# A change to a kernel

A Trainium2 kernel in raw Bass. Each change is traced through the code before it is run; then its result is given, and at the end why.

## The inputs

From the reference program:

~~~python
D_MODEL = 1024
BATCH = 1
SEQ = 256
DEPTH = 2
N_A_LAYERS = DEPTH // 2
N_B_LAYERS = DEPTH - N_A_LAYERS
D_FF = ((8 * D_MODEL // 3) + 127) // 128 * 128
CONV_WIDTH = 31
HEAD_DIM = 128
N_HEADS = D_MODEL // HEAD_DIM
MOBA_BLOCK = 256
MOBA_TOPK = 3
Q_CHUNK = 32
RMS_EPS = 1e-6
LN_EPS = 1e-5
MACARON_WEIGHT = 0.5
NEG_INF = -1e30
GRID_W = 64
NORM_EPS = 1e-6
NA_HEADS = 8
NA_HEAD_DIM = 64
NA_WIDTH = NA_HEADS * NA_HEAD_DIM
NA_KH_MAX = 8
NA_KW = 16
SSD_D_INNER = D_MODEL
SSD_HEAD_DIM = 64
SSD_HEADS = SSD_D_INNER // SSD_HEAD_DIM
SSD_GROUPS = 4
SSD_STATE = 128
SSD_CONV = 4
SSD_CHUNK = 128
SSD_CONV_DIM = SSD_D_INNER + 2 * SSD_GROUPS * SSD_STATE
DT_MIN = 0.001
DT_MAX = 0.1
EVEN_SPLITS = [NA_WIDTH, 2 * NA_WIDTH, 3 * NA_WIDTH,
               3 * NA_WIDTH + SSD_D_INNER,
               3 * NA_WIDTH + SSD_D_INNER + SSD_CONV_DIM]
EVEN_IN_WIDTH = 3 * NA_WIDTH + SSD_D_INNER + SSD_CONV_DIM + 2 * SSD_HEADS
EVEN_MIX_WIDTH = NA_WIDTH + SSD_D_INNER
def setup_inputs(seed=0):
    out = dict(first_inputs(seed))
    for name, value in second_inputs(seed + 1).items():
        if name != "x":
            out[name + "_2"] = value
    return out
def setup_inputs(seed=0):
    import zlib
    import numpy as np
    out = dict(_drawn_inputs(seed))
    spreads = {}
    factors = {'ffn_norm_post': 3.133,
     'kv_norm': 3.862,
     'even_mix_norm_2': 4.556,
     'na_q_norm_2': 8.0,
     'na_k_norm_2': 8.0,
     'na_rel_bias_2': 8.0,
     'ssd_conv_b_2': 8.0,
     'ssd_D_2': 200.0,
     'ssd_out_norm_2': 6.736,
     'odd_mix_norm_2': 8.0,
     'gqa_q_norm_2': 8.0,
     'gqa_k_norm_2': 8.0,
     'ffn_norm_2': 5.234}
    for name, (base, spread) in spreads.items():
        noise = np.random.default_rng([zlib.crc32(name.encode()), seed]).standard_normal(out[name].shape)
        drawn = base * np.exp(spread * noise) if base else spread * noise
        out[name] = __import__('jax').numpy.asarray(drawn.astype(out[name].dtype))
    for name, factor in factors.items():
        out[name] = (out[name] * factor).astype(out[name].dtype)
    return out
~~~

## The kernel

This version passes the check below. Parts that the changes do not touch are left out, as marked.

~~~python
from contextlib import ExitStack
import numpy as np
import concourse.bass as bass
from concourse import mybir
F32 = mybir.dt.float32
F32R = mybir.dt.float32r
ACT = mybir.ActivationFunctionType
ALU = mybir.AluOpType
AX = mybir.AxisListType
D = 1024
# ... lines 11 to 16 stand in the diff
WINDOW = 160
NF = WINDOW // 2
BIG = 1.0e33
NEG = -1.0e30
GAINS = (["pre00", "post00", "mixpre0", "mixpost0", "pre01", "post01", "pre10", "post10",
# ... lines 22 to 33 left out
N_COLS = _layout(COLS, [("cw", 64), ("cb", 16), ("wdt", 256), ("lng", 8), ("lnb", 8)])
DFT = {"main": 0, "tail": WINDOW, "taps": 2 * WINDOW, "back": 3 * WINDOW}
N_DFT = 3 * WINDOW + 256
def fourier():
# ... lines 38 to 42 left out
    there(DFT["main"], np.arange(128) + TAPS - 1, slice(0, 128))
    there(DFT["tail"], np.arange(TAPS - 1), slice(128 - TAPS + 1, 128))
    there(DFT["taps"], TAPS - 1 - np.arange(TAPS), slice(0, TAPS))
# ... lines 46 to 82 left out
def pack_stream(i):
    out = []
    def cols(w, spans):
# ... lines 86 to 88 left out
    def rows(w, r0):
        out.append(w[r0:r0 + 256].reshape(2, 128, 1024).transpose(1, 0, 2).reshape(128, 2048))
    def ffn(wgu, wd):
        for j in range(NJ):
            cols(wgu, [(256 * j, 256 * j + 256), (FF + 256 * j, FF + 256 * j + 256)])
# ... lines 94 to 98 left out
    for j in range(4):
        cols(i["conv_w_in"][0], [(256 * j, 256 * j + 256), (1024 + 256 * j, 1280 + 256 * j)])
# ... lines 101 to 104 left out
    for j in (2, 3, 0, 1):
        cols(i["w_kv"], [(512 * j, 512 * j + 512)])
    for j in range(2):
        cols(i["attn_w_q"][0], [(512 * j, 512 * j + 512)])
# ... lines 109 to 112 left out
    for c in (1536, 2048, 3584, 4096, 2560, 3072, 0, 512, 1024):
        cols(we, [(c, c + 512)])
# ... lines 115 to 117 left out
    for j in (2, 0, 1):
        cols(i["odd_w_qkv_2"][0], [(512 * j, 512 * j + 512)])
# ... lines 120 to 168 left out
class Steps:
    def __init__(self, sem):
        self.sem, self.n, self.at = sem, 0, {}
    def __call__(self, *step, by=1):
        self.n += by
        assert self.at.setdefault(step, self.n) == self.n, step
        return self.sem, by
# ... lines 176 to 180 left out
class Waits:
    def __init__(self, engine):
        self.engine, self.seen = engine, {}
    def wait_ge(self, steps, *step):
        if isinstance(self.engine, Silent):
            return
        n = steps.at[step]
        if self.seen.get(steps, 0) < n:
            self.engine.wait_ge(steps.sem, n)
            self.seen[steps] = n
# ... lines 191 to 195 left out
def build(nc, x_in, w_in, rows_in, small_in, cols_in, bias_in, taps_in, rpb_in, cst_in, out):
    ctx = ExitStack()
    with ctx:
        def sb(name, shape, dt=F32, stack=ctx):
            return stack.enter_context(nc.sbuf_tensor(name, shape, dt))
        every = []
        def steps(name):
            every.append(Steps(ctx.enter_context(nc.semaphore("s_" + name))))
            return every[-1]
        ps = ctx.enter_context(nc.psum_tensor("ps", [128, 4096], F32))
        def bank(b, n=1):
            return ps[:, 512 * b:512 * (b + n)]
        with ExitStack() as same:
            raw = sb("raw", [128, RAW, 2048], F32, same)
        wl = sb("wl", [128, RAW, 2048], F32R)
        wh = sb("wh", [128, RING, 2048], F32R)
# ... lines 212 to 218 left out
        cols = sb("cols", [128, N_COLS])
        small = sb("small", [128, N_SMALL])
        st = sb("st", [128, 512])
        mhalf = sb("mhalf", [128, 8])
        ones2 = sb("ones2", [2, 128], F32R)
        stats = {}
        def stat(name, n=1):
            if name not in stats:
                stats[name] = (sum(k for _, k in stats.values()), n)
            a, n = stats[name]
            assert a + n <= 512
            return st[:, a:a + n]
# ... lines 231 to 333 left out
        hi, lo, lo_pool = steps("hi"), steps("lo"), steps("lo_pool")
        multiplied = steps("multiplied")
        projected, tail = steps("projected"), steps("tail")
        flipped, turned = steps("flipped"), steps("turned")
        formed = steps("formed")
        scored, valued = steps("scored"), steps("valued")
        squared, act_hi, silu, hT_hi = steps("squared"), steps("act_hi"), steps("silu"), steps("hT_hi")
        kept, exped, copied = steps("kept"), steps("exped"), steps("copied")
        act_lo, hT_lo, scaled, added, product = steps("act_lo"), steps("hT_lo"), steps("scaled"), steps("added"), steps("product")
        peaked, weighed, convolved, roped, made = steps("peaked"), steps("weighed"), steps("convolved"), steps("roped"), steps("made")
        mean, rstd, pooled = steps("mean"), steps("rstd"), steps("pooled")
        landed = [steps(f"landed{n}") for n in range(RAW)]
        gain_in = [steps(f"gain_in{n}") for n in range(NGAIN)]
        x_in0, x_in1, ident_in, cols_in_, small_in_ = (steps(n) for n in ("x0", "x1", "ident", "cols", "small"))
        bias_in_, taps_in_, stored = [steps(f"bias{n}") for n in range(3)], steps("taps"), steps("stored")
        const_in = {n: steps("in_" + n) for n in ("dm", "win", "tri", "mask", "sel", "cs", "dft")}
        nab_in = [steps(f"nab{i}") for i in range(4)]
        ahead = {}
        def split_of(p):
            return (lo_pool, p) if (p,) in lo_pool.at else (lo, p)
        def hi_part(p, k):
            return wh[:, p % RING, :].rearrange("p (k n) -> p k n", k=k)
        def lo_part(p, k):
            return wl[:, p % RAW, :].rearrange("p (k n) -> p k n", k=k)
# ... lines 358 to 370 left out
        def gqa_root(h):
            a = 2 * (h % 8)
            return stat(("r", "qg", h // 8), 16)[:, a:a + 2]
# ... lines 374 to 392 left out
        def spectrum_of(n):
            return n // 2, slice(512 * (n % 2), 512 * (n % 2) + 512)
# ... lines 395 to 397 left out
        class Ring:
            def __init__(self, split):
                self.split, self.next = split, 0
            def room(self, done):
                return self.next < min(done + RING, N_PIECES)
# ... lines 403 to 410 left out
        def tensor_program(pe, on):
# ... lines 412 to 416 left out
            def mm(o, lhs, rhs, start, stop):
                return pe.matmul(o, lhs, rhs, start=start, stop=stop, skip_group_check=False)
            def mm3(o, lh, ll, rh, rl, start, stop):
                mm(o, lh, rh, start, False)
                mm(o, lh, rl, False, False)
                return mm(o, ll, rh, False, stop)
# ... lines 423 to 426 left out
            def project(name, p, t, b, emptied_by, act=(xTh, xTl), bias=None, mid=None):
                on.wait_ge(act_lo, name, t, 1)
                clear(b)
                emptied[b] = [emptied_by]
# ... lines 431 to 440 stand in the diff
                        m.then_inc(*multiplied(p + half))
                    elif half == 1:
                        m.then_inc(*projected(p))
                    if half == 0 and mid:
                        mid()
            def project_t(name, p, act, b0, emptied_by, mid=None):
                on.wait_ge(act_lo, name, 0, 1)
                on.wait_ge(act_lo, name, 1, 1)
                on.wait_ge(*split_of(p))
                on.wait_ge(*split_of(p + 1))
                for n in range(4):
# ... lines 452 to 456 left out
                    for kk in range(8):
                        H, L = hi_part(p + kk // 4, 4), lo_part(p + kk // 4, 4)
                        a, c = H[:, kk % 4, 128 * n:128 * n + 128], L[:, kk % 4, 128 * n:128 * n + 128]
                        mm(o, a, act[0][:, kk, :, :], kk == 0, False)
                        mm(o, c, act[0][:, kk, :, :], False, False)
                        m = mm(o, a, act[1][:, kk, :, :], False, kk == 7)
# ... lines 463 to 468 left out
            def down(stage, p, t, lhs, first, last, emptied_by, mid=None):
                on.wait_ge(*split_of(p))
# ... lines 471 to 473 left out
                for k in range(2):
                    if k and mid:
                        mid()
                    for half in range(2):
                        u = slice(512 * half, 512 * half + 512)
                        m = mm3(bank(2 * t + half), lhs(k)[0], lhs(k)[1], H[:, k, u], L[:, k, u],
# ... lines 480 to 547 left out
            def conv():
# ... lines 549 to 555 left out
                def forward(j, w):
# ... lines 557 to 560 left out
                    for part in range(2):
                        o = bank(b)[0:NF, 256 * part:256 * part + 256]
                        for kt in range(w + 1):
                            rows_of = slice(0, 128) if kt == w else slice(96, 128)
# ... lines 565 to 607 left out
                for t in range(2):
                    for q in range(4):
# ... lines 610 to 616 left out
                        on.wait_ge(*split_of(p))
# ... lines 618 to 705 left out
            def even():
# ... lines 707 to 746 left out
                def decays(u):
# ... lines 748 to 756 left out
                    for r in range(2):
                        g = 64 * r + 32 * l
                        mm(bank(2 + r), ev.trir[g:g + 32, 4, :], spread(ev.selr[g:g + 32, 4 * q:4 * q + 4], 2, 128), False, True).then_inc(*formed("decay", u, r))
# ... lines 760 to 913 left out
            def odd():
# ... lines 915 to 931 left out
                def q_quarter(t, n):
                    p = p0 + 4 + n // 2
                    on.wait_ge(*split_of(p))
# ... lines 935 to 945 left out
                def scores(i):
# ... lines 947 to 949 left out
                    for t in range(2):
                        for hh in range(2):
                            u = slice(64 * hh, 64 * hh + 64)
                            m = mm(bank(4 + hh)[:, 256 * t:256 * t + 256], od.qTg[u, i, 128 * t:128 * t + 128], od.kTg[u, i // 2, :], True, True)
# ... lines 954 to 965 left out
                def values(i):
                    b = gqa_out(i)
                    clear(b)
                    for kk in range(2):
                        on.wait_ge(copied, "gqa", i, kk)
                        for hh in range(2):
                            m = mm(bank(b)[64 * hh:64 * hh + 64, 0:256], od.vg[:, kk, 64 * (i // 2):64 * (i // 2) + 64],
# ... lines 973 to 975 left out
                def out(i, t, mid=None):
                    p, k = p0 + 6 + i // 2, i % 2
                    on.wait_ge(act_lo, "ogqa", i)
                    on.wait_ge(*split_of(p))
# ... lines 980 to 982 left out
                    for half in range(2):
                        if half and mid:
                            mid()
                        u = slice(512 * half, 512 * half + 512)
                        m = mm3(bank(2 * t + half), xTh[:, i, t, :], xTl[:, i, t, :], H[:, k, u], L[:, k, u], i == 0, i == 7)
# ... lines 988 to 1034 left out
                turn(7, 1)
                out(5, 0)
                values(7)
                out(6, 0)
                out(7, 0)
# ... lines 1040 to 1045 stand in the diff
            ffn("b")
            ffn("c")
            attn()
            ffn("d")
            even()
# ... lines 1051 to 1062 left out
            return (multiplied, FIRST[stage] + PIECES[stage] - 1) if t else (tail, stage)
        def filled(p, t):
            return (multiplied, p + 1) if t else (projected, p)
        def input_free(stage):
            return {"conv": (multiplied, FIRST["conv"] + 11), "attn": (multiplied, FIRST["attn"] + 15),
# ... lines 1068 to 1074 stand in the diff
                act.activation(wh[:, p % RING, :], raw[:, p % RAW, :], ACT.Copy).then_inc(*hi(p))
            ring = Ring(split)
            def norm_stat(name, stage, t):
                if stage is None:
                    on.wait_ge((x_in0, x_in1)[t])
# ... lines 1080 to 1085 left out
                act.activation(tmp[:, :] if name in LATE else xn[:, t, :], x[:, t, :], ACT.Square, accum_out=stat(("pre", name, t))).then_inc(*squared(name, t))
            def post_stat(stage, t):
# ... lines 1088 to 1090 left out
                act.activation(tmp[:, :], bank(2 * t, 2), ACT.Square, accum_out=stat(("post", stage, t))).then_inc(*squared("post", stage, t))
            def turn_in(name, t, dst=xTh, free=None):
                for b in range(2):
# ... lines 1094 to 1096 left out
                    act.activation(dst[:, 4 * b:4 * b + 4, t, :], halves(6 + b), ACT.Copy).then_inc(*act_hi(name, t, b))
# ... lines 1098 to 1104 left out
            def tables(j):
                if j == 2:
                    on.wait_ge(const_in["dft"])
                    act.activation(cv.dfh[:, :], cv.df[:, :], ACT.Copy).then_inc(*copied("dft"))
                    on.wait_ge(taps_in_)
                    act.activation(cv.th[:, :], cv.taps[:, :], ACT.Copy).then_inc(*copied("taps"))
                i = j - 2
                if i < 8:
                    on.wait_ge(bias_in_[max(0, i // 2 - 1)])
                    act.activation(cv.bhl[:, 512 * i:512 * i + 512], bias_row_of(i), ACT.Copy).then_inc(*copied("bias", i))
                n = j - 4
                if 0 <= n < 4:
# ... lines 1117 to 1119 left out
                    if part:
                        act.activation(cv.W[:, 1, u], src, ACT.Copy, scale=-1.0)
                    act.activation(cv.W[:, 2 * part, u], src, ACT.Copy).then_inc(*copied("spectra", n))
            def ffn(f, free, beside=None):
                r, name, p0 = rooms[f], ENTRY[f], FIRST[f]
                def gate(j, t):
# ... lines 1126 to 1129 left out
                    act.activation(r.sg[:, j % 2, t, :], bank(ffn_bank(j, t))[:, 0:256], ACT.Silu, scale=stat(("r", name, t))).then_inc(*silu(f, j, t))
                def turn(j, ts):
# ... lines 1132 to 1135 left out
                    u = slice(ts[0], ts[-1] + 1)
                    src = bank(b).rearrange("p (f t n) -> p f t n", f=2, t=2)[:, :, u, :]
                    act.activation(r.hTh[:, j % 2, :, u, :], src, ACT.Copy).then_inc(*hT_hi(f, j, ts[0]))
# ... lines 1139 to 1175 left out
            def conv():
# ... lines 1177 to 1182 left out
                def u_hi(j, t):
# ... lines 1184 to 1186 left out
                    act.activation(cv.uh[:, j % 2, t, :], cv.u[:, j % 2, t, :], ACT.Copy).then_inc(*act_hi("u", j, t))
                def y_hi(j, w):
# ... lines 1189 to 1191 left out
                    act.activation(cv.yh[:, w, :, :], cv.y[:, w, :, :], ACT.Copy).then_inc(*act_hi("y", j, w))
                def keep(j):
                    on.wait_ge(formed, "conv", j)
                    act.activation(cv.ya[:, :, 256 * j:256 * j + 256], halves(2 + j % 2, 2), ACT.Copy).then_inc(*copied("ya", j))
                def begin(t):
                    for b in range(2):
                        u = xn[:, t, 512 * b:512 * b + 512].rearrange("p (k n) -> p k n", k=4)
                        on.wait_ge(cols_in_)
                        on.wait_ge(flipped, "convout", t, b)
                        on.wait_ge(flipped, "mixpre0", t, 1)
                        for k in range(4):
                            c = 4 * b + k
                            g, a = COLS["lng"][0] + c, COLS["lnb"][0] + c
                            s = act.activation(u[:, k, :], bank(6 + b)[:, 128 * k:128 * k + 128], ACT.Silu, bias=cols[:, a:a + 1], scale=cols[:, g:g + 1])
# ... lines 1206 to 1208 left out
                        act.activation(xTh[:, 4 * b:4 * b + 4, t, :], u, ACT.Copy).then_inc(*act_hi("convout", t, b))
# ... lines 1210 to 1248 left out
                on.wait_ge(pooled, "mhalf")
# ... lines 1250 to 1259 left out
            def attention(tag, stage, n_pairs, M, W, oT, free, done, beside):
# ... lines 1261 to 1274 left out
                def turn(i):
                    s = i % 2
                    for kk in range(2):
# ... lines 1278 to 1281 left out
                        act.activation(r.PT[:, s, kk, :, first:256], halves(4 + kk, 2)[:, :, first:256], ACT.Copy).then_inc(*copied(tag, i, kk))
                def values(i):
# ... lines 1284 to 1286 left out
                    if M == 128:
                        act.activation(oT[:, 2 * i:2 * i + 2, :, :], bank(ob).rearrange("p (h t n) -> p h t n", h=2, t=2), ACT.Copy).then_inc(*act_hi("o" + tag, i))
                    else:
                        act.activation(oT[:, i, :, :], bank(ob)[:, 0:256].rearrange("p (t n) -> p t n", t=2), ACT.Copy).then_inc(*act_hi("o" + tag, i))
# ... lines 1291 to 1310 left out
            def attn():
                p0 = FIRST["attn"]
                def v_part(j, t):
                    on.wait_ge(*filled(p0 + 2 * j, t))
                    act.activation(at.vv[:, t, 512 * j:512 * j + 512], bank(pair_bank(j, t)), ACT.Copy).then_inc(*copied("vv", j, t))
                def heads(what, p, dst, j, b0, scale):
                    for n in range(2):
                        h = 4 * j + 2 * n
                        on.wait_ge(*(projected, p) if n == 0 else used(p))
                        act.activation(dst[:, h:h + 2, :], halves(b0 + n, 2), ACT.Copy, scale=scale).then_inc(*copied(what, j, n))
# ... lines 1321 to 1345 left out
            def even():
# ... lines 1347 to 1350 left out
                def z_part(j, t):
                    on.wait_ge(*filled(p0 + 2 * j, t))
                    act.activation(ev.zs[:, t, 512 * j:512 * j + 512], bank(pair_bank(j, t)), ACT.Silu).then_inc(*silu("z", j, t))
                def fixed():
# ... lines 1355 to 1358 left out
                    act.activation(ev.trir[:, 1:3, :], ev.act[:, 0:2, :], ACT.Copy).then_inc(*copied("masks"))
# ... lines 1360 to 1362 left out
                    act.activation(ev.winr[:, :], ev.win[:, :], ACT.Copy).then_inc(*copied("win"))
                def take(i, n):
# ... lines 1365 to 1367 left out
                    on.wait_ge(pooled, "xp")
                    if i:
                        on.wait_ge(convolved, "xp", i - 1, n)
                    act.activation(ev.xp[:, 2 * n:2 * n + 2, 2:258], halves(b, 2), ACT.Copy).then_inc(*copied("xp", i, n))
# ... lines 1372 to 1376 left out
                def gate(i, n):
                    ch = 4 * GROUPS[i] + 2 * n
                    on.wait_ge(convolved, "xp", i, n)
                    act.activation(ev.xc[:, ch:ch + 2, :], ev.xc[:, ch:ch + 2, :], ACT.Silu).then_inc(*silu("xc", 2 * i + n))
# ... lines 1381 to 1388 left out
                def sums():
                    on.wait_ge(formed, "sums")
                    act.activation(ev.trir[:, 4, :], bank(3)[:, 0:128], ACT.Copy).then_inc(*copied("sums"))
                def sum_rows():
                    on.wait_ge(made, "sums_row")
                    act.activation(ev.trir[:, 4, :], ev.act[:, 2, :], ACT.Copy).then_inc(*copied("fr"))
                def state_products(t):
                    on.wait_ge(formed, "cb", t)
                    act.activation(ev.cb[:, t, :, :], bank(2 if t else 4, 2).rearrange("p (g n) -> p g n", g=4), ACT.Copy).then_inc(*copied("cb", t))
# ... lines 1398 to 1405 left out
                def qk_turn(j, t, b):
# ... lines 1407 to 1409 left out
                    act.activation((ev.kTn if j else ev.qTn)[:, :, 128 * t:128 * t + 128], halves(b), ACT.Copy).then_inc(*copied("qk", j, t))
                def x_turn(b):
                    for t in range(2):
                        on.wait_ge(flipped, "xs", t, b)
                        on.wait_ge(flipped, "evenmix", t, 1)
                        act.activation(xn[:, t, 512 * b:512 * b + 512], bank(t), ACT.Copy).then_inc(*copied("xs", t, b))
# ... lines 1416 to 1423 left out
                def v_part(t):
                    on.wait_ge(*filled(p0 + 16, t))
                    act.activation(ev.vn[:, t, :], bank(6 + t), ACT.Copy).then_inc(*copied("vn", t))
# ... lines 1427 to 1432 left out
                def turn_ssd(l):
                    for b in range(2):
                        on.wait_ge(flipped, "ssd", l, b)
                        on.wait_ge(multiplied, p0 + 17)
                        act.activation(xTh[:, 4 * b:4 * b + 4, l, :], halves((2 if l else 6) + b), ACT.Copy).then_inc(*act_hi("ssd", l, b))
# ... lines 1438 to 1445 left out
                def turn(i, kk):
# ... lines 1447 to 1452 left out
                    act.activation(hood_PT(i)[:, kk, :, :], halves(hood_bank(i, kk), 2), ACT.Copy).then_inc(*copied("hood", i, kk))
                def values(i):
                    on.wait_ge(valued, "hood", i)
                    on.wait_ge(squared, "ssd", 1)
                    act.activation(ev.oTh[:, i, :, :], bank(5)[:, 0:256].rearrange("p (t n) -> p t n", t=2), ACT.Copy).then_inc(*act_hi("ohood", i))
                on.wait_ge(cols_in_)
                on.wait_ge(act_lo, "evenmix", 0, 1)
                act.activation(ev.wdh[:, :, :], wd, ACT.Copy).then_inc(*copied("wd"))
# ... lines 1461 to 1472 left out
                act.activation(ev.dtT[:, :], bank(2)[0:32, 0:256], ACT.Copy).then_inc(*copied("dtT"))
# ... lines 1474 to 1555 left out
                on.wait_ge(pooled, "mhalf")
                act.activation(stat("table2"), mhalf[:, 0:1], ACT.Silu)
# ... lines 1558 to 1569 left out
            def odd():
# ... lines 1571 to 1575 left out
                def v_copy(t):
                    on.wait_ge(made, "kg", t)
                    act.activation(od.vg[:, t, :], bank(2 * t)[:, 256:512], ACT.Copy).then_inc(*copied("vg", t))
                def k_copy(t):
                    on.wait_ge(flipped, "kg", t)
                    act.activation(od.kTg[:, :, 128 * t:128 * t + 128], halves(6 + t), ACT.Copy).then_inc(*copied("kTg", t))
# ... lines 1582 to 1587 left out
                def q_turn(j, t):
                    on.wait_ge(flipped, "qg", j, t)
                    act.activation(od.qTg[:, 4 * j:4 * j + 4, 128 * t:128 * t + 128], halves(gqa_turn_bank(j, t)), ACT.Copy).then_inc(*copied("qTg", j, t))
# ... lines 1591 to 1600 left out
                def turn(i, kk):
# ... lines 1602 to 1604 left out
                    act.activation(r.PT[:, i % 2, kk, :, :], halves(gqa_bank(i, kk), 2), ACT.Copy).then_inc(*copied("gqa", i, kk))
                def values(i):
                    on.wait_ge(valued, "gqa", i)
                    on.wait_ge(multiplied, p0 + 5)
                    act.activation(xTh[:, i, :, :], bank(gqa_out(i))[:, 0:256].rearrange("p (t n) -> p t n", t=2), ACT.Copy).then_inc(*act_hi("ogqa", i))
                ring.need(p0 + 2)
                on.wait_ge(pooled, "mhalf")
                act.activation(stat("table3"), mhalf[:, 0:1], ACT.Exp)
# ... lines 1613 to 1652 left out
                turn(7, 0)
                turn(7, 1)
                values(7)
                seam("odd", 0, p0 + 8)
# ... lines 1657 to 1663 stand in the diff
            ring.fill(2, 0)
            ffn("a", None, tables)
            conv()
            ffn("b", (multiplied, FIRST["conv"] + 11))
            ffn("c", input_free("b"))
            attn()
            ffn("d", (multiplied, FIRST["attn"] + 15))
            even()
            ffn("e", (multiplied, FIRST["even"] + 23))
            odd()
# ... lines 1674 to 1680 stand in the diff
            def pre_scale(name, stage, t, of=None):
                if name not in LATE:
                    on.wait_ge(rstd, of or name, t)
                on.wait_ge(gain_in[GAINS.index(name) % NGAIN], name)
                if of:
                    on.wait_ge(flipped, of, t, 1)
                elif stage is None:
                    on.wait_ge((x_in0, x_in1)[t])
# ... lines 1689 to 1693 left out
                else:
                    STT(xn[:, t, :], x[:, t, :], stat(("r", of or name, t)), gain(name), ALU.mult, ALU.mult).then_inc(*scaled(name, t))
            def post_scale(stage, t):
# ... lines 1697 to 1706 left out
                STT(tmp[:, :], bank(2 * t, 2), stat(("r", "post", stage, t)), gain(POST[stage]), ALU.mult, ALU.mult).then_inc(*product("post", stage, t))
                on.wait_ge(product, "post", stage, t)
                TT(x[:, t, :], x[:, t, :], tmp[:, :], ALU.add).then_inc(*added(stage, t))
            def turn_in(name, t, dst=(xTh, xTl)):
                for b in range(2):
                    on.wait_ge(act_hi, name, t, b)
                    u = slice(4 * b, 4 * b + 4)
                    TT(dst[1][:, u, t, :], halves(6 + b), dst[0][:, u, t, :].bitcast(F32), ALU.subtract).then_inc(*act_lo(name, t, b))
# ... lines 1715 to 1723 left out
            def tables(j):
                if j == 2:
                    on.wait_ge(copied, "dft")
                    TT(cv.dfl[:, :], cv.df[:, :], cv.dfh[:, :].bitcast(F32), ALU.subtract).then_inc(*made("dft"))
                    on.wait_ge(copied, "taps")
                    TT(cv.tl[:, :], cv.taps[:, :], cv.th[:, :].bitcast(F32), ALU.subtract).then_inc(*made("taps"))
                i = j - 2
                if i < 8:
                    row, both = bias_row_of(i), cv.bhl[:, 512 * i:512 * i + 512]
                    on.wait_ge(copied, "bias", i)
                    TT(row, row, both.bitcast(F32), ALU.subtract).then_inc(*made("bias_lo", i))
# ... lines 1735 to 1738 left out
            def ffn(f, beside=None):
                r, name, p0 = rooms[f], ENTRY[f], FIRST[f]
                def gate(j, t):
                    on.wait_ge(silu, f, j, t)
                    STT(r.hb[:, j % 2, t, :], bank(ffn_bank(j, t))[:, 256:512], stat(("r", name, t)), r.sg[:, j % 2, t, :], ALU.mult, ALU.mult).then_inc(*product(f, j, t))
                def turn(j, ts):
                    u = slice(ts[0], ts[-1] + 1)
                    src = bank(turn_bank(j, ts[0])).rearrange("p (f t n) -> p f t n", f=2, t=2)[:, :, u, :]
                    on.wait_ge(hT_hi, f, j, ts[0])
                    TT(r.hTl[:, j % 2, :, u, :], src, r.hTh[:, j % 2, :, u, :].bitcast(F32), ALU.subtract).then_inc(*hT_lo(f, j, ts[0]))
# ... lines 1749 to 1790 left out
            def conv():
# ... lines 1792 to 1796 left out
                def u_lo(j, t):
                    on.wait_ge(act_hi, "u", j, t)
                    TT(cv.ul[:, j % 2, t, :], cv.u[:, j % 2, t, :], cv.uh[:, j % 2, t, :].bitcast(F32), ALU.subtract).then_inc(*act_lo("u", j, t))
                def filtered(j, w):
                    src = bank(6 + w)[0:NF, :].rearrange("p (a n) -> p a n", a=2)
                    crossed = bass.AP(tensor=src.tensor, offset=src.offset + 256, ap=[list(src.ap[0]), [-256, 2], [1, 256]])
                    u = slice(256 * j, 256 * j + 256)
# ... lines 1804 to 1809 left out
                def y_lo(j, w):
                    on.wait_ge(act_hi, "y", j, w)
                    TT(cv.yl[:, w, :, :], cv.y[:, w, :, :], cv.yh[:, w, :, :].bitcast(F32), ALU.subtract).then_inc(*act_lo("y", j, w))
# ... lines 1813 to 1817 left out
                def begin(t):
                    for b in range(2):
# ... lines 1820 to 1822 left out
                        TT(xTl[:, v, t, :], u, xTh[:, v, t, :].bitcast(F32), ALU.subtract).then_inc(*act_lo("convout", t, b))
# ... lines 1824 to 1871 left out
                for t in range(2):
                    on.wait_ge(made, "bn", t, 3)
                    dve.bn_aggr(stat(("mv", t), 2), stat(("bn", t), 24)).then_inc(*made("mv", t))
                for t in range(2):
                    on.wait_ge(made, "mv", t)
                    on.wait_ge(rstd, "ln", t)
                    for b in range(2):
                        u = cv.ya[:, t, 512 * b:512 * b + 512]
                        TS(u, u, stat(("mv", t), 2)[:, 0:1], stat(("r", "ln", t)), ALU.subtract, ALU.mult).then_inc(*kept("ya", t, b))
# ... lines 1881 to 1888 left out
            def attention(tag, stage, n_pairs, M, W, oT, pool, bias, done, beside):
# ... lines 1890 to 1914 left out
                def values(i):
# ... lines 1916 to 1921 left out
                    TT(oT[1][:, d, :, :], src, oT[0][:, d, :, :].bitcast(F32), ALU.subtract).then_inc(*act_lo("o" + tag, i))
# ... lines 1923 to 1970 left out
            def head_sum(dst, n, *name):
                on.wait_ge(squared, *name)
                dve.tensor_reduce(stat(("ss", *name), n), dst, AX.X, ALU.add).then_inc(*peaked(*name))
            def head_scale(dst, src, n, *name):
                on.wait_ge(rstd, *name)
                TT(dst, src.rearrange("p (h d) -> p h d", d=64), spread(stat(("r", *name), n), 2, 64), ALU.mult).then_inc(*made(*name))
            def even():
# ... lines 1978 to 2002 left out
                def steps_middle():
# ... lines 2004 to 2006 left out
                    STT(d[5], d[3], -1.0, d[2], ALU.add, ALU.subtract).then_inc(*made("off"))
# ... lines 2008 to 2010 left out
                def steps_end():
                    on.wait_ge(made, "off_by")
                    on.wait_ge(copied, "ln")
                    TT(d[4], d[4], d[5], ALU.subtract).then_inc(*made("log"))
                    on.wait_ge(made, "log")
                    STT(d[0], d[0], 0.0, d[4], ALU.max, ALU.add).then_inc(*made("step"))
                    on.wait_ge(made, "step")
# ... lines 2018 to 2023 left out
                def sums():
# ... lines 2025 to 2027 left out
                    TT(ev.act[:, 0, :], bank(3)[:, 0:128], ev.trir[:, 4, :].bitcast(F32), ALU.subtract).then_inc(*made("sums_lo"))
# ... lines 2029 to 2102 left out
                def turn_ssd(l):
                    for b in range(2):
                        on.wait_ge(act_hi, "ssd", l, b)
                        u = slice(4 * b, 4 * b + 4)
                        TT(xTl[:, u, l, :], halves((2 if l else 6) + b), xTh[:, u, l, :].bitcast(F32), ALU.subtract).then_inc(*act_lo("ssd", l, b))
# ... lines 2108 to 2135 left out
                def values(i):
                    on.wait_ge(act_hi, "ohood", i)
                    TT(ev.oTl[:, i, :, :], bank(5)[:, 0:256].rearrange("p (t n) -> p t n", t=2), ev.oTh[:, i, :, :].bitcast(F32), ALU.subtract).then_inc(*act_lo("ohood", i))
                on.wait_ge(copied, "wd")
                TT(ev.wdl[:, :, :], wd, ev.wdh[:, :, :].bitcast(F32), ALU.subtract).then_inc(*made("wd"))
# ... lines 2141 to 2239 left out
            def odd():
# ... lines 2241 to 2254 left out
                def rope(m, src, n, t, dst, *name):
# ... lines 2256 to 2260 left out
                    before.append(name)
# ... lines 2262 to 2300 left out
                def values(i):
                    on.wait_ge(act_hi, "ogqa", i)
                    TT(xTl[:, i, :, :], bank(gqa_out(i))[:, 0:256].rearrange("p (t n) -> p t n", t=2), xTh[:, i, :, :].bitcast(F32), ALU.subtract).then_inc(*act_lo("ogqa", i))
# ... lines 2304 to 2338 left out
                values(6)
                ring.fill(1, p0 + 8)
                values(7)
                seam("odd", 0, p0 + 8)
                turn_in(AFTER["odd"], 0)
# ... lines 2344 to 2349 stand in the diff
            ring.fill(2, 0)
            on.wait_ge(ident_in)
            TS(ones2[:, :], ident[0:2, :], 0.0, 1.0, ALU.mult, ALU.add).then_inc(*made("ones2"))
            ffn("a", tables)
            conv()
# ... lines 2355 to 2362 left out
        def gpsimd_program(pool, on):
            def root(name, ss, mul, add, n=1, to=None):
                v, r = stat(("v", *name), n), stat(("r", *name), n) if to is None else to
                pool.tensor_scalar(v, ss, mul, add, ALU.mult, ALU.add).then_inc(*mean(*name))
                on.wait_ge(mean, *name)
                on.wait_ge(pooled, "mhalf")
                pool.tensor_tensor(r, v, mhalf[:, 0:n], ALU.pow).then_inc(*rstd(*name))
            def pre_root(name, t):
                on.wait_ge(squared, name, t)
                root((name, t), stat(("pre", name, t)), 1.0 / D, 1e-6)
            def post_root(stage, t):
                m = 4.0 if stage in HALF else 1.0
                on.wait_ge(squared, "post", stage, t)
                root(("post", stage, t), stat(("post", stage, t)), m / D, m * 1e-6)
# ... lines 2377 to 2382 left out
            def conv():
                for t in range(2):
                    on.wait_ge(made, "mv", t)
                    root(("ln", t), stat(("mv", t), 2)[:, 1:2], 1.0, 1e-5)
                seam("conv")
            def even():
                on.wait_ge(act_lo, "evenmix", 0, 1)
                pool.memset(ev.xp[:, :, 0:2], 0.0)
                pool.memset(ev.xp[:, :, 258:260], 0.0).then_inc(*pooled("xp"))
                def qk_root(j, t):
                    mul, add = (1.0 / 64, 1e-6) if j else (1.0, 64e-6)
                    on.wait_ge(peaked, "qk", j, t)
                    root(("qk", j, t), stat(("ss", "qk", j, t), 8), mul, add, 8)
                def group_root(l):
                    on.wait_ge(squared, "ssd", l)
                    root(("ssd", l), stat(("ssd", l), 4), 1.0 / 256, 1e-6, 4)
# ... lines 2399 to 2405 left out
            def odd():
                def head_root(name, n):
                    on.wait_ge(peaked, *name)
                    mul, add = (1.0 / 64, 1e-6) if name[0] == "kg" else (1.0, 64e-6)
                    to = None if name[0] == "kg" else stat(("r", "qg", name[1]), 16).rearrange("p (h t) -> p t h", t=2)[:, name[2], :]
                    root(name, stat(("ss", *name), n), mul, add, n, to)
                head_root(("kg", 0), 4)
                head_root(("kg", 1), 4)
                head_root(("qg", 0, 0), 8)
                head_root(("qg", 0, 1), 8)
                head_root(("qg", 1, 0), 8)
# ... lines 2417 to 2422 stand in the diff
            conv()
            seam("b")
            seam("c")
            seam("attn")
# ... lines 2427 to 2429 left out
            odd()
        def sync_program(sp, on):
            loaded = [0]
            def fetch(upto):
# ... lines 2434 to 2440 stand in the diff
                return (product, "post", post[name], 1) if name in post else (made, "ssd_out", 1) if name == "ssdnorm" else (scaled, name, 1)
            def load_gains(first, last):
                for i in range(first, last + 1):
                    if i >= NGAIN:
                        on.wait_ge(*gain_used(GAINS[i - NGAIN]))
                    sp.dma_start(gains[:, i % NGAIN, :], spread(rows_in[i, :], 0, 128)).then_inc(*gain_in[i % NGAIN](GAINS[i], by=16))
            def constant(dst, name, n, step):
                a = CST[name][0]
                sp.dma_start(dst, cst_in[:, a:a + n]).then_inc(*const_in[step](by=16))
            def nab_load(i):
# ... lines 2451 to 2455 left out
                    on.wait_ge(formed, "out", 7)
                dst = hood_bias(i)
                for r in range(4):
                    for j in range(4):
# ... lines 2460 to 2468 stand in the diff
            sp.dma_start(cv.brow[:, :], spread(bias_in[0, 3072:4096], 0, 2)).then_inc(*bias_in_[2](by=16))
            on.wait_ge(squared, "pre00", 1)
            sp.dma_start(tmp[0:2, :], spread(bias_in[0, 2048:3072], 0, 2)).then_inc(*bias_in_[1](by=16))
            fetch(10)
            on.wait_ge(flipped, "pre00", 1, 1)
            sp.dma_start(xn[0:2, :, :], spread(bias_in[0, 0:2048], 0, 2).rearrange("p (t n) -> p t n", t=2)).then_inc(*bias_in_[0](by=16))
            fetch(40)
            load_gains(3, 5)
            fetch(52)
            load_gains(6, 7)
            fetch(85)
            load_gains(8, 9)
            fetch(118)
            load_gains(10, 11)
            on.wait_ge(act_lo, "kv", 0, 1)
            constant(at.dm[:, :, :].rearrange("p t n -> p (t n)"), "dm", 512, "dm")
            fetch(122)
            load_gains(12, 12)
            fetch(134)
            load_gains(13, 14)
            fetch(167)
            load_gains(15, 16)
# ... lines 2491 to 2495 left out
            fetch(184)
# ... lines 2497 to 2499 left out
            fetch(191)
            load_gains(17, 17)
            fetch(224)
            on.wait_ge(act_lo, "oddmix", 0, 1)
            constant(od.cs[:, :, :, :].rearrange("p a t n -> p (a t n)"), "cos", 256, "cs")
            fetch(N_PIECES)
            out_v = out.rearrange("(t p) d -> p t d", p=128)
            for t in range(2):
# ... lines 2508 to 2520 stand in the diff
            program(Silent(), Waits(Silent()))
        for s in every:
            s.n = 0
        for program, engine in programs:
# ... lines 2525 to 2546 left out
~~~

## The check

Each version is built for the chip and then run in the instruction-level simulator with its race detector on. The run must end, and the outputs must be finite and agree with the reference within bounds. A version can fail by a data race, a semaphore race, a deadlock, NaN or inf, wrong values, a read of memory that it has not written, or a refusal by the build. The simulator fills memory that was never written with NaN and refuses most reads of bytes that still belong to an earlier tile.

## Change 1, to the kernel above

~~~diff
--- before.py
+++ after.py
@@ -11,6 +11,7 @@
 FF = 2816
 NJ = FF // 256
 RAW = 7
+HALVED = 4
 RING = 5
 TAPS = 31
 NGAIN = 3
@@ -431,10 +432,15 @@
                 if bias is not None:
                     mm(bank(b), ones2[:, :], bias, True, False)
                 for half in range(2):
-                    on.wait_ge(*split_of(p + half))
+                    if p + half < HALVED:
+                        on.wait_ge(lo, p + half, "half")
+                    else:
+                        on.wait_ge(*split_of(p + half))
                     H, L = hi_part(p + half, 4), lo_part(p + half, 4)
                     for k in range(4):
                         kk = 4 * half + k
+                        if k == 2 and p + half < HALVED:
+                            on.wait_ge(lo, p + half)
                         m = mm3(bank(b), act[0][:, kk, t, :], act[1][:, kk, t, :], H[:, k, :], L[:, k, :],
                                 kk == 0 and bias is None, kk == 7)
                     if t == 1:
@@ -1040,6 +1046,10 @@
                 out(5, 1)
                 out(6, 1)
                 out(7, 1, lambda: turn_in(AFTER["odd"], 0))
+            on.wait_ge(pooled, "still")
+            still = wl[:, RAW - 1, :]
+            for _ in range(16):
+                mm(bank(5), still[:, 0:128], still[:, 128:640], True, True)
             turn_in("pre00", 0)
             ffn("a", spectrum)
             conv()
@@ -1068,7 +1078,18 @@
                     "even": (multiplied, FIRST["even"] + 23), "odd": (multiplied, FIRST["odd"] + 9)}.get(
                 stage, (multiplied, ffn_cols(stage, NJ - 1) + 1) if stage in rooms else None)
         def scalar_program(act, on):
+            begun = []
+            def split_half(p, n):
+                u, step = slice(1024 * n, 1024 * n + 1024), (p,) if n else (p, "half")
+                on.wait_ge(landed[p], *step)
+                act.activation(wh[:, p, u], raw[:, p, u], ACT.Copy).then_inc(*hi(*step))
+                begun.append((p, n))
             def split(p):
+                if p < HALVED:
+                    for n in range(2):
+                        if (p, n) not in begun:
+                            split_half(p, n)
+                    return
                 on.wait_ge(landed[p % RAW], p)
                 if p >= RING:
                     on.wait_ge(*used(p - RING))
@@ -1657,7 +1678,10 @@
                 turn_in(AFTER["odd"], 0, free=(tail, "odd"))
                 ring.fill(1, p0 + 9)
                 seam("odd", 1, p0 + 10)
+            on.wait_ge(pooled, "mhalf")
+            act.activation(stat("table0"), mhalf[:, 0:1], ACT.Silu)
             norm_stat("pre00", None, 0)
+            split_half(0, 0)
             turn_in("pre00", 0)
             ring.fill(2, 0)
             norm_stat("pre00", None, 1)
@@ -1674,7 +1698,18 @@
             ffn("f", (multiplied, FIRST["odd"] + 9))
         def vector_program(dve, on):
             TT, TS, STT = dve.tensor_tensor, dve.tensor_scalar, dve.scalar_tensor_tensor
+            begun = []
+            def split_half(p, n):
+                u, step = slice(1024 * n, 1024 * n + 1024), (p,) if n else (p, "half")
+                on.wait_ge(hi, *step)
+                TT(wl[:, p, u], raw[:, p, u], wh[:, p, u].bitcast(F32), ALU.subtract).then_inc(*lo(*step))
+                begun.append((p, n))
             def split(p):
+                if p < HALVED:
+                    for n in range(2):
+                        if (p, n) not in begun:
+                            split_half(p, n)
+                    return
                 on.wait_ge(hi, p)
                 TT(wl[:, p % RAW, :], raw[:, p % RAW, :], wh[:, p % RING, :].bitcast(F32), ALU.subtract).then_inc(*lo(p))
             ring = Ring(split)
@@ -2344,6 +2379,7 @@
                 ring.fill(1, p0 + 9)
                 seam("odd", 1, p0 + 10)
             pre_scale("pre00", None, 0)
+            split_half(0, 0)
             turn_in("pre00", 0)
             ring.fill(2, 0)
             pre_scale("pre00", None, 1)
@@ -2417,6 +2453,7 @@
                 head_root(("qg", 1, 1), 8)
                 seam("odd")
             pool.memset(mhalf[:, :], -0.5).then_inc(*pooled("mhalf"))
+            pool.memset(wl[:, RAW - 1, 0:640].bitcast(F32), 0.0).then_inc(*pooled("still"))
             for t in range(2):
                 pre_root("pre00", t)
             seam("a")
@@ -2434,7 +2471,11 @@
                 for p in range(loaded[0], upto):
                     if p >= RAW:
                         on.wait_ge(*used(p - RAW))
-                    sp.dma_start(raw[:, p % RAW, :], w_in[p]).then_inc(*landed[p % RAW](p, by=16))
+                    if p < HALVED:
+                        sp.dma_start(raw[:, p, 0:1024], w_in[p, :, 0:1024]).then_inc(*landed[p](p, "half", by=16))
+                        sp.dma_start(raw[:, p, 1024:2048], w_in[p, :, 1024:2048]).then_inc(*landed[p](p, by=16))
+                    else:
+                        sp.dma_start(raw[:, p % RAW, :], w_in[p]).then_inc(*landed[p % RAW](p, by=16))
                 loaded[0] = upto
             def gain_used(name):
                 post = {g: s for s, g in POST.items()}
@@ -2460,9 +2501,12 @@
                         off = 2 * i * 465 + (j - r + 7) * 31 - 48
                         src = bass.AP(tensor=rpb_in.tensor, offset=off, ap=[[1, 64], [465, 2], [1, 64]])
                         sp.dma_start(dst[64 * (r % 2):64 * (r % 2) + 64, r // 2, :, 64 * j:64 * j + 64], src).then_inc(*nab_in[i](i, by=16) if (r, j) == (3, 3) else nab_in[i](i, r, j, by=16))
+            load_gains(0, 0)
+            fetch(2)
+            sp.dma_start(x[:, 1, :], x_v[:, 1, :]).then_inc(*x_in1(by=16))
+            fetch(7)
             sp.dma_start(small[:, :], spread(small_in[0, :], 0, 128)).then_inc(*small_in_(by=16))
-            load_gains(0, 0)
-            fetch(7)
+            sp.dma_start(cols[:, :], cols_in).then_inc(*cols_in_(by=16))
             load_gains(1, 2)
             constant(cv.df[:, :], "dft", N_DFT, "dft")
             sp.dma_start(cv.taps[:, :], taps_in).then_inc(*taps_in_(by=16))
@@ -2508,13 +2552,11 @@
                 on.wait_ge(added, "f", t)
                 sp.dma_start(out_v[:, t, :], x[:, t, :]).then_inc(*stored(t, by=16))
             on.wait_ge(stored, 1)
-        x_v = x_in.rearrange("(t p) d -> p t d", p=128)
         def first_loads(act, on):
             act.dma_start(x[:, 0, :], x_v[:, 0, :]).then_inc(*x_in0(by=16))
             act.dma_start(ident[:, :], cst_in[:, 0:128]).then_inc(*ident_in(by=16))
-            act.dma_start(x[:, 1, :], x_v[:, 1, :]).then_inc(*x_in1(by=16))
-            act.dma_start(cols[:, :], cols_in).then_inc(*cols_in_(by=16))
             scalar_program(act, on)
+        x_v = x_in.rearrange("(t p) d -> p t d", p=128)
         programs = ((tensor_program, nc.tensor), (first_loads, nc.scalar), (vector_program, nc.vector),
                     (gpsimd_program, nc.gpsimd), (sync_program, nc.sync))
         for program, _ in programs:
~~~

### Trace

1. The diff, hunk by hunk.
- `HALVED = 4` is added.
- `project`: pieces 0 to 3 wait on `lo (p,"half")`, then on `lo (p)` at k == 2.
- Tensor start: a wait on `pooled "still"`, then 16 matmuls into bank 5 from `wl[:, 6, 0:640]`.
- Scalar and vector `split`: pieces 0 to 3 go in two column halves, with `begun` recording what is done. `split_half(0, 0)` is placed early on both engines.
- Scalar: an early `stat("table0")` Silu after `pooled "mhalf"`.
- GpSimd: a memset of `wl[:, 6, 0:640]` that increments `pooled "still"`.
- Sync `fetch`: two DMAs on one `landed[p]` for p < 4.
- Sync start: loads are reordered, and `x[:,1]` and `cols` move here from the scalar queue.
- `x_v` is defined after `first_loads` but before the programs run.

2. Column halves. Half 0 is columns 0:1024. `hi_part(p, 4)` gives k rows of 512 columns, so k = 0, 1 lie in 0:1024 and k = 2, 3 in 1024:2048. The wait at `k == 2` matches. For p = 0: `hi` half is 1, full is 2, and `lo` likewise. Piece 1 gives 3 and 4, and piece 3 gives 7 and 8. For p < 4, `p % RING` and `p % RAW` both equal p, so the slot indices agree. Pieces 0 to 3 belong to ffn "a" by `fetch` order. `on.wait_ge(lo, p, "half")` needs that name on `lo`, and `split_half` gives it there. Whether the ring places any piece below 4 in `lo_pool` is in lines left out, but the ring calls the same `split`.

3. Order of `begun`. The scalar engine runs `split_half(0,0)`, then `turn_in`, then `ring.fill(2, 0)`, where `split(0)` does only half 1. The vector engine does the same. The programs are traced once with `Silent` and once for real. `begun` is local to each program call, so it starts empty each time. `Steps` asserts equal numbers across passes, and the order repeats.

4. Does `landed[p]` carry a sound intermediate wait? `landed[0](0,"half",by=16)` is step 16 and `landed[0](0,by=16)` is step 32. The scalar engine waits for 16 while both DMAs can be in flight, since sync issues them back to back with no wait. The Trainium skill's page on DMA says each engine posts its own +1 and that two DMAs in flight on one semaphore can fill each other's count. So `>= 16` can be met by 15 increments of the first and one of the second. This is a real hazard of class C. Whether the detector sees it depends on how it treats two DMAs of one queue, which the printed code does not show. By contrast, the passing code keeps one semaphore per slot.

5. The moved loads. `x_in1`, `cols_in_` and `small_in_` keep their own semaphores, and the waits `on.wait_ge((x_in0, x_in1)[t])` and `cols_in_` still name them. Nothing earlier writes `x[:,1]` or `cols`. `x_v` is a closure variable of `build`, bound before the program loop, so `sync_program` finds it.

6. `stat("table0")` writes a fresh column of `st` and reads `mhalf` after `pooled "mhalf"`. The 512-column total is asserted; one column is added, and the total cannot be formed from the printed lines.

7. The warm-up operand. `still[:, 0:128]` is a 128×128 stationary operand and `still[:, 128:640]` a moving one of 512 columns. The output is one full bank, so the shapes are legal. The memset covers 0:640, exactly what is read, and `on.wait_ge(pooled, "still")` orders it before the reads. The memset writes through an F32 view while the matmul reads F32R. `ones2` is instead made by a vector op straight into F32R. Whether the builder objects is not shown. Bank 5's later use is by the same in-order tensor queue, and its readers wait for later matmuls.

8. Who else owns `wl[:, 6, :]`? The vector write of piece 6 waits on `hi(6)`. The scalar split of 6 waits `used(1)`, a tensor step after the warm-up, so that overwrite is ordered.

9. Is `wl` memory its own? The allocation reads `with ExitStack() as same: raw = sb("raw", [128, RAW, 2048], F32, same)`, and the block ends before `wl = sb("wl", [128, RAW, 2048], F32R)`. The raw tensor is freed on leaving the block, and `wl` of the same 57344 bytes per partition is allocated next, so it takes the same bytes. Two lines agree with that: the vector split is slot-wise `wl = raw - wh`, and `fetch` refills `raw[:, p % RAW]` only after `used(p - RAW)`, a tensor step. Had `wl` been separate, the vector read of `raw` would have sufficed. The name `same` says it as well. So `wl[:, 6, 0:640]` is `raw[:, 6, 0:640]`.

10. Who writes `raw[:, 6, :]` at the start? Sync runs `load_gains(0, 0)`, `fetch(2)` (four half DMAs), the `x[:,1]` load, then `fetch(7)` for p = 2..6. At p = 6, `if p >= RAW` is false (6 < 7), so there is no wait. `sp.dma_start(raw[:, 6, :], w_in[6])` is issued with no dependence on `pooled` or on any tensor step. `load_gains(0,0)` has i = 0 < NGAIN and does not wait either. The sync queue has met no wait at all by then.

11. The other side: GpSimd memsets those bytes after one small memset, with no wait on `landed[6]`, and the tensor engine reads them in 16 matmuls. The write by DMA against the write by GpSimd is unordered, and so is the DMA write against the matmul reads. If the memset came last, 640 columns of piece 6 would be zeros; the usual order spoils only the discarded warm-up product. No semaphore relates the two on any schedule.

12. Remaining places. The halved split is also in place on shared bytes, and half 1's DMA writes disjoint columns, so it does not touch half 0. Its wait `landed[p] >= 32` is the total and sound.

13. Weighing. The unordered accesses to slot 6 exist on every schedule and come in the first instructions of GpSimd and sync, before the first half piece can land. The shared-count wait on `landed[p]` is a second fault, met later and less surely reported. The dtype view of the memset is a smaller risk at build. The forecast is a data race on the bytes shared by `raw` and `wl` slot 6.

Verdict before the run: it fails with a data race (chance of passing: 6 in 100).

### Result

The version failed with a data race.

~~~text
RaceCondition: Single-core race (core 0)
WRITE(raw) without proper synchronization with prior op READ(wl) which is PE instruction #16, but this WRITE is only synchronized with PE instructions through #0. The current op is SDMA packets on HWDGE queue of SP (qSPDynamicHW) engines 0,1,2,3,4,5,6,7,8,9,10,11,12,13,14,15 (#12 on engine 0).
Prior Instruction I-65 :  PE Matmult out=[dt.float32@ps_set+2560:[[4096, 128], [1, 512]]] in=[dt.float32r@wl_set+12416:[[14336, 128], [1, 512]], dt.float32r@wl_set+12288:[[14336, 128], [1, 128]]] start_tensor_calc=True stop_tensor_calc=True tile_size=(128, 128) tile_position=(0, 0) 
Current Instruction I-12389 :  SP DMACopy out=[dt.float32@raw_set+12288:[[14336, 128], [1, 2048]]] in=[dt.float32@in_w_set+1572864:[[2048, 128], [1, 2048]]] queue=qSPDynamicHW mode=Copy oob_is_err=True cce_op=AluOpType.bypass single_packet=False ant_dge_precooked=True  update:S[s_landed6]+=16
~~~

## Trying a fix

Steps 9 to 11 found it: SP instruction I-12389 writes `raw` slot 6 while PE matmul #16 (I-65) reads `wl` slot 6. The piece 6 load must wait for the last warm-up matmul, which itself follows the memset. Step 4's partly counted `landed[p]` wait needs separate semaphores.

~~~diff
--- before.py
+++ after.py
@@ -345,4 +345,5 @@
         mean, rstd, pooled = steps("mean"), steps("rstd"), steps("pooled")
         landed = [steps(f"landed{n}") for n in range(RAW)]
+        landed_half = [steps(f"landed_half{n}") for n in range(HALVED)]
         gain_in = [steps(f"gain_in{n}") for n in range(NGAIN)]
         x_in0, x_in1, ident_in, cols_in_, small_in_ = (steps(n) for n in ("x0", "x1", "ident", "cols", "small"))
@@ -1050,5 +1051,6 @@
             still = wl[:, RAW - 1, :]
             for _ in range(16):
-                mm(bank(5), still[:, 0:128], still[:, 128:640], True, True)
+                m = mm(bank(5), still[:, 0:128], still[:, 128:640], True, True)
+            m.then_inc(*formed("still"))
             turn_in("pre00", 0)
             ffn("a", spectrum)
@@ -1082,5 +1084,5 @@
             def split_half(p, n):
                 u, step = slice(1024 * n, 1024 * n + 1024), (p,) if n else (p, "half")
-                on.wait_ge(landed[p], *step)
+                on.wait_ge((landed if n else landed_half)[p], p)
                 act.activation(wh[:, p, u], raw[:, p, u], ACT.Copy).then_inc(*hi(*step))
                 begun.append((p, n))
@@ -2470,8 +2472,10 @@
             def fetch(upto):
                 for p in range(loaded[0], upto):
+                    if p == RAW - 1:
+                        on.wait_ge(formed, "still")
                     if p >= RAW:
                         on.wait_ge(*used(p - RAW))
                     if p < HALVED:
-                        sp.dma_start(raw[:, p, 0:1024], w_in[p, :, 0:1024]).then_inc(*landed[p](p, "half", by=16))
+                        sp.dma_start(raw[:, p, 0:1024], w_in[p, :, 0:1024]).then_inc(*landed_half[p](p, by=16))
                         sp.dma_start(raw[:, p, 1024:2048], w_in[p, :, 1024:2048]).then_inc(*landed[p](p, by=16))
                     else:
~~~

`formed("still")` rises when the sixteenth matmul completes, so the piece 6 load follows both the memset and every warm-up read. The warm-up waits only for GpSimd, so no cycle of waits arises. Each half load now has its own full count of 16, and four more semaphores should fit. The remaining risk is a fault in the moved loads or in left-out lines, including any that use `formed`; that risk is moderate. Chance of passing: 77 in 100.

The patched version passed the check.

The run confirms that the patched version passes as a whole (it was not run on a chip). The wait on `formed("still")` cures the race and keeps the warm-up. It gives up overlap: the piece 6 load, and every load behind it on the sync queue, waits for sixteen matmuls. A warm-up operand in a `wh` slot, which no printed DMA fills, is another place to mend, if the scalar engine's first split into that slot is ordered after the warm-up: `split` has no wait of its own on the tensor engine for `p < RING`. The separate `landed_half` semaphores were not tested alone, so that hunk is not proven.

## Why change 1 failed

The rule, from the message and the code: a DMA's write must be synchronized with a compute engine's prior reads of the same bytes, under whichever tensor name they were read. Before change 1 the same unwaited load was safe as printed, because nothing printed touched slot 6 earlier.

On a chip (not run), the reported pair spoils only a discarded product. The memset is equally unordered with the load, so it could zero 640 columns of piece 6.

The trace in hindsight. The forecast was right. Steps 9 and 10 decided it, and step 11 gave both pairs; the message names the matmul read. Step 13's "before the first half piece can land" has no support in the code or the message. The result confirms the sharing inferred in step 9, and the instruction printed with float32r operands shows that the build accepted the warm-up, which closes step 7's doubt. The second fault of step 4 was reported by no run. It is real by rule: the second half's increments are ordered neither after the wait nor, across engines, after the increments that the wait counts. The patched version does not have it.

To carry over. When added work borrows part of a buffer, find every tensor allocated over the same bytes and check that its first loads, which often have no wait, are ordered with the borrowed reads and writes.
